# A change to a kernel

A Trainium2 kernel in raw Bass. Each change is traced through the code before it is run; then its result is given, and at the end why.

## The inputs

From the reference program:

~~~python
D_MODEL = 1024
BATCH = 1
SEQ = 2048
DEPTH = 1
N_MIXERS = 4
EPS = 1e-6
Q_BLOCK = 128
CHUNK = 64
ML_HEADS = 8
ML_DV = D_MODEL // ML_HEADS
ML_DQK = D_MODEL // (2 * ML_HEADS)
SB_HEADS = 16
SB_DH = D_MODEL // SB_HEADS
FX_HEADS = 16
FX_DH = D_MODEL // FX_HEADS
GLA_HEADS = 4
GLA_DK = D_MODEL // (2 * GLA_HEADS)
GLA_DV = D_MODEL // GLA_HEADS
GLA_RANK = 16
GLA_TAU = 16.0
D_FF = ((8 * D_MODEL + 3 * 256 - 1) // (3 * 256)) * 256
ML_IN = 2 * ML_HEADS * ML_DQK + 2 * ML_HEADS * ML_DV + 2 * ML_HEADS
SB_IN = 3 * SB_HEADS * SB_DH
FX_IN = 4 * FX_HEADS * FX_DH + FX_HEADS
GLA_IN = 2 * GLA_HEADS * GLA_DK + 2 * GLA_HEADS * GLA_DV + GLA_RANK
kernel_name = 'hybrid_mlstm_stickbreak_fox_gla_trunk'
_drawn_inputs = setup_inputs
def setup_inputs(seed: int = 0) -> dict:
    key = jax.random.key(seed)
    keys = jax.random.split(key, 26)
    f32 = jnp.float32
    def nrm(i, shape, scale):
        return jax.random.normal(keys[i], shape, f32) * scale
    n_ml = len(range(0, DEPTH, N_MIXERS))
    n_sb = len(range(1, DEPTH, N_MIXERS))
    n_fx = len(range(2, DEPTH, N_MIXERS))
    n_gla = len(range(3, DEPTH, N_MIXERS))
    d = D_MODEL
    ml_b_if = jnp.concatenate([
        jnp.broadcast_to(nrm(10, (n_ml, ML_HEADS), 0.1), (n_ml, ML_HEADS)),
        jnp.linspace(3.0, 6.0, ML_HEADS, dtype=f32)[None, :] + nrm(11, (n_ml, ML_HEADS), 0.1)], axis=-1)
    return {
        'x': nrm(0, (BATCH, SEQ, d), 1.0),
        'mix_norm_g': 1.0 + nrm(1, (DEPTH, d), 0.05),
        'ffn_norm_g': 1.0 + nrm(2, (DEPTH, d), 0.05),
        'ffn_w_gate': nrm(3, (DEPTH, d, D_FF), d ** -0.5),
        'ffn_w_up': nrm(4, (DEPTH, d, D_FF), d ** -0.5),
        'ffn_w_down': nrm(5, (DEPTH, D_FF, d), D_FF ** -0.5),
        'ml_w_in': nrm(6, (n_ml, d, ML_IN), d ** -0.5),
        'ml_b_if': ml_b_if,
        'ml_norm_g': 1.0 + nrm(7, (n_ml, ML_HEADS * ML_DV), 0.05),
        'ml_w_out': nrm(8, (n_ml, ML_HEADS * ML_DV, d), (ML_HEADS * ML_DV) ** -0.5),
        'sb_w_in': nrm(9, (n_sb, d, SB_IN), d ** -0.5),
        'sb_w_out': nrm(12, (n_sb, SB_HEADS * SB_DH, d), (SB_HEADS * SB_DH) ** -0.5),
        'fx_w_in': nrm(13, (n_fx, d, FX_IN), d ** -0.5),
        'fx_b_f': jnp.linspace(2.0, 5.0, FX_HEADS, dtype=f32)[None, :] + nrm(14, (n_fx, FX_HEADS), 0.1),
        'fx_q_norm_g': 1.0 + nrm(15, (n_fx, FX_DH), 0.05),
        'fx_k_norm_g': 1.0 + nrm(16, (n_fx, FX_DH), 0.05),
        'fx_w_out': nrm(17, (n_fx, FX_HEADS * FX_DH, d), (FX_HEADS * FX_DH) ** -0.5),
        'gla_w_in': nrm(18, (n_gla, d, GLA_IN), d ** -0.5),
        'gla_w_gate_up': nrm(19, (n_gla, GLA_RANK, GLA_HEADS * GLA_DK), GLA_RANK ** -0.5),
        'gla_b_gate': nrm(20, (n_gla, GLA_HEADS * GLA_DK), 0.1),
        'gla_norm_g': 1.0 + nrm(21, (n_gla, GLA_HEADS * GLA_DV), 0.05),
        'gla_w_out': nrm(22, (n_gla, GLA_HEADS * GLA_DV, d), (GLA_HEADS * GLA_DV) ** -0.5),
    }
def setup_inputs(seed=0):
    import zlib
    import numpy as np
    out = dict(_drawn_inputs(seed))
    spreads = {}
    factors = {}
    for name, (base, spread) in spreads.items():
        noise = np.random.default_rng([zlib.crc32(name.encode()), seed]).standard_normal(out[name].shape)
        drawn = base * np.exp(spread * noise) if base else spread * noise
        out[name] = jnp.asarray(drawn.astype(out[name].dtype))
    for name, factor in factors.items():
        out[name] = (out[name] * factor).astype(out[name].dtype)
    return out
~~~

## The kernel

This version passes the check below. Parts that the changes do not touch are left out, as marked.

~~~python
from contextlib import ExitStack
import concourse.bass as bass
from concourse import mybir
F32 = mybir.dt.float32
F32R = mybir.dt.float32r
BF16 = mybir.dt.bfloat16
ALU = mybir.AluOpType
ACT = mybir.ActivationFunctionType
AX_X = mybir.AxisListType.X
P = 128
D = 1024
SEQ = 2048
HEADS = 8
# ... lines 14 to 19 left out
TOK = SEQ // HALVES
TILES = TOK // P
NB = 512
TBS = TOK // NB
VW = DV + 1
BLOCKS = 24
GROUPS = FF // (2 * P)
MASKED = -1e30
FEED = ("P1", "P2", "P6", "P5", "P7", "P3", "P4")
DRAIN = ("P1", "P5", "P6", "P3", "P7", "P2", "P4")
STORED = ("P1", "P2", "P6", "P5", "P7", "P3", "P4")
ON_X = ("P1", "P6", "P7", "P4")
PG = BLOCKS // 2
PU = 7 * PG
PRING = 6
Q_GROUPS, V_GROUPS, O_GROUPS = range(0, 4), range(4, 8), range(8, 12)
NE = 7 * GROUPS
NF = 14 * GROUPS
# ... lines 38 to 44 stand in the diff
    ("B22", 0, 5, 4), ("B22", 5, 11, 8), ("B21", 0, 2, 8), ("B21", 10, 11, 10), ("B21", 2, 10, 12),
)
LOAD_AT = {6: 5, 7: 9, 8: 26, 9: 27, 10: 28}
def down_load_of(kind, n):
# ... lines 49 to 64 stand in the diff
    x_rows = x[0].rearrange("(t p) d -> t p d", p=P)
# ... lines 66 to 71 left out
    with ExitStack() as ctx:
# ... lines 73 to 80 left out
        def place(name, at, shape, dt):
            return nc.alloc_sbuf_tensor_at(name, shape, dt, offset=at)
# ... lines 83 to 87 left out
        KB = 1024
        r_u = region(64 * KB)
        r_v = region(TILES * HEADS * VW * 4)
        r_q = region(32 * KB)
# ... lines 92 to 101 left out
        gain1 = place("gain1", r_q + 12 * KB, [P, D], F32)
        t_rows0 = [place(f"t_rows0_{i}", r_u + (16 + 2 * i) * KB, [P, NB], F32) for i in range(3)]
        raw_first = place("raw_first", r_c + 24 * KB, [P, KD, 2 * P], F32)
# ... lines 105 to 112 stand in the diff
        cols = place("cols", r_a + 8 * KB, [P, TOK], F32)
        t0, t1, t2, t3 = [place(f"t{i}", r_v + (24 + 2 * i) * KB, [HEADS, NB], F32) for i in range(4)]
        t4 = place("t4", r_b + 12 * KB, [HEADS, NB], F32)
# ... lines 116 to 153 left out
        not_first = small("not_first", [HEADS, NB], BF16)
        if_raw = small("if_raw", [P, KD, 2 * HEADS])
        bias = small("bias", [P, 1])
        head_g = small("head_g", [P, HEADS])
        m_end = small("m_end", [HEADS, 1])
        m_prev = small("m_prev", [HEADS, TILES])
        nm_end = small("nm_end", [HEADS, TILES])
# ... lines 161 to 163 left out
        junk_at = region(2 * KB)
        junk = place("junk", junk_at, [P, D], BF16)
# ... lines 166 to 175 stand in the diff
        h_hbm = nc.dram_tensor("h_hbm", [SEQ // P, P, D], F32, kind="Internal").ap()
        proj_hbm = nc.dram_tensor("proj_hbm", [HALVES, 3, TILES, P, 8, P], F32, kind="Internal").ap()
        def banks(b, n=1):
            return ps[:, b:b + n, :].rearrange("p b n -> p (b n)")
        EPS_SET, IDENT_SET, PICK_SET, CONST_SET = 1, 3, 6, 12
# ... lines 181 to 196 left out
        bias_loaded = sem("bias_loaded")
        out_stored = sem("out_stored")
        last_stored = sem("last_stored")
        const_pool = sem("const_pool")
        const_dve = sem("const_dve")
        prep_done = sem("prep_done")
# ... lines 203 to 210 left out
        xn_done = sem("xn_done")
        t_made = sem("t_made")
        t_made_pool = sem("t_made_pool")
        turned = sem("turned")
        op_hi_done = sem("op_hi_done")
        op_lo_done = sem("op_lo_done")
        if_hi_done = sem("if_hi_done")
        if_lo_done = sem("if_lo_done")
        if_done = sem("if_done")
        p_summed = sem("p_summed")
        p_hi_done = sem("p_hi_done")
        p_lo_done = sem("p_lo_done")
        p_fed = sem("p_fed")
        p_act = sem("p_act")
        p_dve = sem("p_dve")
        o_step = sem("o_step")
        o_gated = sem("o_gated")
        gate_dve = sem("gate_dve")
        gate_act = sem("gate_act")
# ... lines 230 to 268 left out
        drained = sem("drained")
        added = sem("added")
        quad_done = sem("quad_done")
        def past(count):
            return count + 1
# ... lines 274 to 287 left out
        def proj_source(g, q):
# ... lines 289 to 292 left out
            return {"P1": raw[g % 2][:, lower, first], "P2": raw[g % 2][:, upper, first],
                    "P6": raw[g % 2][:, lower, first], "P5": raw[g % 2][:, lower, second],
                    "P7": raw[g % 2][:, lower, second], "P3": raw[g % 2][:, upper, first],
                    "P4": raw[g % 2][:, upper, second]}[FEED[q]]
        def x_slot(h, i):
            if i == 7:
# ... lines 299 to 307 stand in the diff
            if n < 4 and stage:
                return (0, 2)[n % 2]
            return (4, 6)[n % 2]
        def unit_read(stage, n):
            b = unit_bank(stage, n)
            part = "A" if n < 4 else part_of(stage, n)
# ... lines 314 to 317 left out
            return four(banks(b))
        def unit_home(stage, n, lo):
# ... lines 320 to 326 stand in the diff
            if part == "B":
                return t23_op[:, :, lo, :, now]
            return t4_op[:, p, lo, :, :]
        def rows_of(stage, i):
            h, second = stage // 2, stage % 2
            if not second:
# ... lines 333 to 344 stand in the diff
            group(0, 0)
# ... lines 346 to 497 left out
        def _(pool):
# ... lines 499 to 518 left out
            def sum_late(stage, p):
                late = rows_of(stage, 4 + p)
                _, t2r, t4r = t_rows(stage, p)
                made = stage * 8 + 2 * p
                pool.wait_ge(t_made, made + 1)
                nc.gpsimd.tensor_tensor(late[:, 0:NB], late[:, NB:D], late[:, 0:NB], ALU.subtract)\
                    .then_inc(t_made_pool, 1)
                pool.wait_ge(t_made, made + 2)
                early = rows_of(stage, p)
                nc.gpsimd.tensor_tensor(t4r, early[:, NB:D], t2r, ALU.subtract).then_inc(t_made_pool, 1)
# ... lines 529 to 534 stand in the diff
                if h == 0:
                    for row, first in ((0, 0), (32, HEADS)):
                        pool.dma_start(bias[row:row + HEADS, :],
                                       b_if[0, first:first + HEADS].rearrange("(p a) -> p a", a=1))\
# ... lines 539 to 547 stand in the diff
                def store_block(g, k):
# ... lines 549 to 634 left out
        def _(act):
# ... lines 636 to 643 left out
            def norm1_sum(h, i):
                slot, count = x_slot(h, i)
                act.wait_ge(x_loaded[slot], count)
                n = 2 * h * TILES + i
                if i >= 2:
                    act.wait_ge(xn_done, n - 1)
                norm_sum(n, x_in[slot][:, :], junk[:, :])
            def op_hi(stage, n):
                act.wait_ge(turned, stage * OP_UNITS + n + 1)
                nc.scalar.copy(unit_home(stage, n, 0), unit_read(stage, n)).then_inc(op_hi_done, 1)
            def proj_hi(h, n):
                g, q = unit_of(n)
                if g < 2 and q < 2:
                    act.wait_ge(first_loaded[g], h * 16 + 16)
# ... lines 658 to 664 stand in the diff
                if g in (2, 3):
                    nc.scalar.mul(out_, in_, float(DQK) ** -0.5).then_inc(p_hi_done, 1)
                else:
                    nc.scalar.copy(out_, in_).then_inc(p_hi_done, 1)
            act.wait_ge(const_pool, EPS_SET)
            for h in range(HALVES):
                st = 2 * h
                def split_if():
                    act.wait_ge(if_loaded, 16)
# ... lines 674 to 718 stand in the diff
                    if step == 0:
                        act.wait_ge(gate_dve, g + 5)
                        nc.scalar.activation(t2[:, :], t2[:, :], ACT.Exp).then_inc(gate_act, 1)
                        act.wait_ge(gate_act, a + 1)
# ... lines 723 to 737 left out
                def keep_unit(g, q):
# ... lines 739 to 747 left out
                    if q == 3:
                        nc.scalar.copy(k[2][:, :], banks(v_bank)).then_inc(p_act, 1)
                    if q == 6 and g in O_GROUPS:
# ... lines 751 to 756 stand in the diff
                    if k != 3:
                        act.wait_ge(p_dve, dve_at(h, g, i + 1))
# ... lines 759 to 761 left out
                        act.wait_ge(o_step, step + 2)
                    else:
                        act.wait_ge(p_act, act_at(h, g, 4))
# ... lines 765 to 779 stand in the diff
# ... lines 780 to 783 left out
# ... lines 784 to 792 stand in the diff
# ... lines 793 to 963 left out
        def _(dve):
# ... lines 965 to 981 left out
            def norm1_rows(h, i):
                if i == 0:
                    dve.wait_ge(gain_loaded, h * 32 + 16)
                    dve.sem_inc(dve_passed, 1)
                x = x_in[x_slot(h, i)[0]]
                norm_rows(2 * h * TILES + i, x[:, :], gain1[:, :], x[:, :])
            def sum_early(stage, p):
                early, late = rows_of(stage, p), rows_of(stage, 4 + p)
                t1r, t2r, _ = t_rows(stage, p)
                dve.wait_ge(xn_done, stage * TILES + 4 + p + 1)
                if stage % 2 or p:
                    dve.wait_ge(turned, stage * OP_UNITS + p + 1)
                nc.vector.tensor_tensor(t1r, late[:, 0:NB], early[:, 0:NB], ALU.subtract).then_inc(t_made, 1)
                dve.wait_ge(t_made, stage * 8 + 2 * p + 1)
                nc.vector.tensor_tensor(t2r, late[:, NB:D], t1r, ALU.subtract).then_inc(t_made, 1)
            def op_lo(stage, n):
                dve.wait_ge(op_hi_done, stage * OP_UNITS + n + 1)
                nc.vector.tensor_tensor(unit_home(stage, n, 1), unit_read(stage, n),
                                        unit_home(stage, n, 0).bitcast(F32), ALU.subtract).then_inc(op_lo_done, 1)
            def proj_lo(h, n):
                g, q = unit_of(n)
                dve.wait_ge(p_hi_done, h * PU + n + 1)
                out_, in_, hi = four(pring[n % PRING][:, 1, :]), proj_source(g, q), four(pring[n % PRING][:, 0, :].bitcast(F32))
                if g in (2, 3):
                    nc.vector.scalar_tensor_tensor(out=out_, in0=in_, scalar=float(DQK) ** -0.5, in1=hi,
                                                   op0=ALU.mult, op1=ALU.subtract).then_inc(p_lo_done, 1)
                else:
                    nc.vector.tensor_tensor(out_, in_, hi, ALU.subtract).then_inc(p_lo_done, 1)
# ... lines 1010 to 1029 stand in the diff
                    dve.wait_ge(p_lo_done, h * PU + unit_at(g, 3) + 1)
                    nc.vector.tensor_tensor(w[:, lower, second], w[:, upper, second], w[:, lower, first], ALU.subtract)\
                        .then_inc(p_summed, 1)
            def add_product(h, i):
                bank = 4 if DRAIN[i] in ON_X else 0
# ... lines 1035 to 1050 left out
            for h in range(HALVES):
                st = 2 * h
                def split_if():
                    dve.wait_ge(if_hi_done, h + 1)
                    if_parts = if_w[:, :, :].rearrange("p k (a c) -> p k a c", c=32)
                    nc.vector.tensor_tensor(if_parts[:, :, 2:4, 0:HEADS],
# ... lines 1057 to 1062 stand in the diff
                    op_lo(0, 0)
                    norm1_rows(0, 2)
# ... lines 1065 to 1071 left out
                    proj_lo(0, 1)
                    norm1_rows(0, 5)
# ... lines 1074 to 1206 stand in the diff
                            .then_inc(colt_kept, 1)
# ... lines 1208 to 1458 left out
                for e in range(3, NE):
                    drain_lo(e)
                    if e >= GROUPS + 2 and (e - 2) % GROUPS == 0:
                        add_product(h, (e - 2) // GROUPS - 1)
# ... lines 1463 to 1470 stand in the diff
                    add_product(h, 6)
        @block.tensor
        def _(pe):
# ... lines 1474 to 1484 left out
            def turn_unit(stage, n):
# ... lines 1486 to 1495 left out
                if n < 4:
                    pe.wait_ge(xn_done, stage * TILES + n + 1)
                    rows = rows_of(stage, n)
# ... lines 1499 to 1505 stand in the diff
                if part == "A":
                    pe.wait_ge(t_made, made + 1)
                    turn_four(t1r, bank)
                    last = turn_four(rows[:, NB:D], bank + 1)
# ... lines 1510 to 1522 left out
            def moved(kind, part, k):
                if kind == "P4":
                    return t4_op[:, :, part, k, :]
                return moving[kind][part][:, k, :]
            start_at_one(pe, drained)
# ... lines 1528 to 1538 stand in the diff
                        pe.wait_ge(p_dve, dve_at(h, g - 3, 3))
                    if kind == "P6":
                        pe.wait_ge(p_act, act_at(h, g, 1))
# ... lines 1542 to 1545 left out
                    if kind == "P3":
                        pe.wait_ge(p_act, act_at(h, g, 3))
                    if kind == "P4":
# ... lines 1549 to 1555 stand in the diff
                        pe.matmul(banks(bank), w[:, 0, now], moved(kind, 0, k), start=False, stop=False,
# ... lines 1557 to 1563 stand in the diff
                    for k in range(KD):
                        steps += [(k, u_lo[:, t, k, :]), (k, u_hi[:, t, k, :])]
# ... lines 1566 to 1572 stand in the diff
                        turn_unit(0, n)
# ... lines 1574 to 1605 stand in the diff
                            last = pe.transpose(ps[:, 6 + c // 4, (c % 4) * P:(c % 4) * P + P], cols[:, tile_cols(c)],
                                                ident[:, :])
                        last.then_inc(colt_turned, 1)
                def spread(c):
                    now = tile_cols(c)
# ... lines 1611 to 1822 left out
~~~

## The check

Each version is built for the chip and then run in the instruction-level simulator with its race detector on. The run must end, and the outputs must be finite and agree with the reference within bounds. A version can fail by a data race, a semaphore race, a deadlock, NaN or inf, wrong values, a read of memory that it has not written, or a refusal by the build. The simulator fills memory that was never written with NaN and refuses most reads of bytes that still belong to an earlier tile. The race detector takes semaphore waits and drains, with what follows from them, as order. Queue order serves between TensorE's matmuls and transposes, except in the row-tile case below; on another engine it does not order a compute instruction's write after an earlier compute instruction's read, whatever the distance. It also counts as data races, when nothing orders them, two engines on one PSUM bank and 32-partition quadrant, reads included; two matmuls from different row tiles of one tiling mode into one bank and quadrant; and two Pool instructions in which different Q7 cores both read or both write the same 16 partitions, the cores being counted from each operand's start partition. A wait on an engine's compute instruction covers its earlier compute instructions. Most reads of SBUF or PSUM bytes last written under another tensor's name are refused, padding included.

## Change 1, to the kernel above

~~~diff
--- before.py
+++ after.py
@@ -38,7 +38,15 @@
 RING = 7
 OP_UNITS = 16
 ROWS_AT = {36: 0, 39: 1, 42: 2, 46: 3, 50: 4, 54: 5, 58: 6, 71: 7}
-SUMS_AT = 52
+SUMS_AT = {52: 0, 71: 1, 73: 2, 75: 3}
+FIRST_UNITS = [("B", 0), ("C", 0), ("B", 1), ("B", 2), ("B", 3), ("A", 0), ("A", 1), ("A", 2), ("A", 3), ("C", 1),
+               ("C", 2), ("C", 3)]
+GATE_DVE = (0, 0, 8, 9, 10, 11, 12, 13, 14, 18)
+GATE_ACT = (0, 13, 15)
+GATE_NEXT = 16
+GATE_NEXT_DVE = (20, 21)
+GATE_NEXT_ACT = 22
+COLT_AT = 38
 TURN_AT = 69
 DOWN_LOADS = (
     ("B11", 0, 4, 2), ("B11", 4, 8, 2), ("B11", 8, 11, 4), ("B12", 0, 4, 6), ("B12", 4, 8, 6), ("B12", 8, 11, 10),
@@ -49,16 +57,19 @@
     return next(i for i, (k, a, b, _) in enumerate(DOWN_LOADS) if k == kind and a <= n < b)
 def unit_at(g, q):
     if g < 2:
-        return 2 * g + q if q < 2 else 2 + 5 * g + q
+        return 2 * g + q if q < 2 else 4 + g if q == 2 else 3 + 4 * g + q
     return 7 * g + q
 def unit_of(n):
     return next((g, q) for g in range(PG) for q in range(7) if unit_at(g, q) == n)
 def act_at(h, g, i):
-    n = (g + 1 if i == 1 else 3 * g + i + 1) if g < 2 else 4 * g + i
+    n = (2 * i - 1 + g if i < 3 else 2 + 2 * g + i) if g < 2 else 4 * g + i
     return h * 4 * PG + n
 def dve_at(h, g, i):
     n = (g + 1 if i == 1 else 2 * g + i + 1) if g < 2 else 3 * g + i
     return h * 3 * PG + n
+def sum_at(h, g, i):
+    n = (2 * g + i if i < 3 else 2 + 2 * g + i) if g < 2 else 4 * g + i
+    return h * 4 * PG + n
 def made_of(i, part=0):
     return i if i < 4 else 4 + 3 * (i - 4) + part
 def mlstm_layer(nc, x, mix_norm_g, ffn_norm_g, w_gate, w_up, w_down, w_in, b_if, norm_g, w_out, out):
@@ -105,8 +116,8 @@
         pring_at = [r_a + 12 * KB, r_q + 8 * KB, r_b + 8 * KB, r_q, r_q + 4 * KB, r_q + 12 * KB]
         pring = [place(f"pring{i}", at, [P, 2, NB], F32R) for i, at in enumerate(pring_at)]
         raw = [place(f"raw{s}", at, [P, KD, 2 * P], F32) for s, at in enumerate((r_b, r_v + 16 * KB))]
-        pkept = [[place(f"pkept{s}_{i}", r_q + (16 + 8 * s + 2 * i) * KB, [P, NB], F32) for i in range(4)]
-                 for s in range(2)]
+        pkept = [[place(f"pkept{s}_{i}", r_q + at * KB, [P, NB], F32) for i, at in enumerate(ats)]
+                 for s, ats in enumerate(((20, 22, 16, 18), (24, 26, 28, 30)))]
         if_w = place("if_w", r_b + 12 * KB, [P, KD, P], F32R)
         negm = place("negm", r_a, [P, TOK], F32R)
         wint = place("wint", r_a + 4 * KB, [P, TOK], F32R)
@@ -166,10 +177,8 @@
         hv = small("hv", [P, 10, HEADS])
         assert top[0] <= nc.sbuf_usable_end, (top[0], nc.sbuf_usable_end)
         pick_src = place("pick_src", r_q, [P, HEADS, P], F32)
-        t2_spare = [place(f"t2_spare{i}", at, [P, NB], F32) for i, at in
-                    enumerate((r_v + 24 * KB, r_v + 26 * KB, junk_at))]
-        t2_first = [[t_rows0[1], t2_spare[0], t2_spare[1], t2_spare[2]],
-                    [t_rows0[1], t2_spare[2], t2_spare[0], t2_spare[1]]]
+        t2_first = [t_rows0[1]] + [place(f"t2_first{i}", r_u + at * KB, [P, NB], F32) for i, at in
+                                   enumerate((22, 48, 50))]
         t2_second = [place(f"t2_second{i}", r_q + (16 + 2 * i) * KB, [P, NB], F32) for i in range(4)]
         ps = ctx.enter_context(nc.psum_tensor("ps", [P, 8, NB], F32))
         ops_hbm = nc.dram_tensor("ops_hbm", [HALVES, 7, GROUPS, P, NB], F32, kind="Internal").ap()
@@ -299,9 +308,9 @@
                 return (7, 16) if h == 0 else (0, 48)
             return (i, h * 16 + 16)
         def part_of(stage, n):
-            return ("BCA", "ABC")[stage % 2][(n - 4) % 3]
-        def unit_for(stage, i, part):
-            return made_of(i, ("BCA", "ABC")[stage % 2].index(part))
+            return FIRST_UNITS[n - 4][0] if stage % 2 == 0 else "ABC"[(n - 4) % 3]
+        def pair_of(stage, n):
+            return FIRST_UNITS[n - 4][1] if stage % 2 == 0 else (n - 4) // 3
         def unit_bank(stage, n):
             if stage % 2:
                 return (2, 6, 4, 2)[n] if n < 4 else (6, 4)[n % 2]
@@ -320,7 +329,7 @@
             u = u_lo if lo else u_hi
             if n < 4:
                 return u[:, 0, :, n * P:n * P + P]
-            p, part = (n - 4) // 3, part_of(stage, n)
+            p, part = pair_of(stage, n), part_of(stage, n)
             now = slice(p * P, p * P + P)
             if part == "A":
                 return u[:, 1, :, now]
@@ -333,12 +342,14 @@
                 return x_in[x_slot(h, i)[0]]
             return res[:, i, :] if i < 6 else xn2[7 - i]
         def t_rows(stage, p):
-            h, second = stage // 2, stage % 2
+            second = stage % 2
             if not second and p == 0:
                 return t_rows0[0][:, :], t_rows0[1][:, :], t_rows0[2][:, :]
             early = rows_of(stage, p)
-            t2r = t2_second[p] if second else t2_first[h][p]
+            t2r = t2_second[p] if second else t2_first[p]
             return early[:, 0:NB], t2r[:, :], early[:, NB:D]
+        def gate_bank(t):
+            return 7 if t else 1
         def tile_cols(c):
             return slice(c * P, c * P + P)
         def groups_in_turn(engine, group):
@@ -529,6 +540,8 @@
             for h in range(HALVES):
                 st = 2 * h
                 if h:
+                    for p in range(1, 4):
+                        sum_late(st, p)
                     pool.wait_ge(e_lo_done, past(h * NE))
                     pool.wait_ge(drained, past(h * NE))
                 nc.gpsimd.memset(if_w[:, :, :].bitcast(F32), 0.0).then_inc(prep_done, 1)
@@ -539,9 +552,8 @@
                             .then_inc(bias_loaded, 16)
                     pool.dma_start(head_g[:, :], norm_g[0].rearrange("(h p) -> p h", p=P),
                                    allow_slow_non_contiguous=True).then_inc(bias_loaded, 16)
-                    sum_late(st, 0)
-                for p in range(1, 4):
-                    sum_late(st, p)
+                    for p in range(4):
+                        sum_late(st, p)
                 pool.wait_ge(turned, st * OP_UNITS + OP_UNITS)
                 for tile in (cols[:, :], negm[:, :].bitcast(F32), wint[:, :].bitcast(F32)):
                     nc.gpsimd.memset(tile, 0.0).then_inc(prep_done, 1)
@@ -658,7 +670,7 @@
                 elif q in (0, 1, 6):
                     act.wait_ge(raw_loaded[g % 2], h * 96 + 16 * (g // 2) + 16)
                 else:
-                    act.wait_ge(p_summed, h * 4 * PG + 4 * g + {2: 2, 3: 2, 4: 4, 5: 3}[q])
+                    act.wait_ge(p_summed, sum_at(h, g, {2: 2, 3: 2, 4: 4, 5: 3}[q]))
                 if n >= PRING:
                     act.wait_ge(p_fed, h * PU + n - PRING + 1)
                 out_, in_ = four(pring[n % PRING][:, 0, :]), proj_source(g, q)
@@ -674,45 +686,6 @@
                     act.wait_ge(prep_done, h * 4 + 1)
                     nc.scalar.copy(if_w[:, :, :].rearrange("p k (a c) -> p k a c", c=32)[:, :, 0:2, 0:HEADS],
                                    if_raw[:, :, :].rearrange("p k (a c) -> p k a c", a=2)).then_inc(if_hi_done, 1)
-                if h == 0:
-                    nc.scalar.preload_act_table_set("natural_log_exp_and_others")
-                    norm1_sum(0, 0)
-                    norm1_sum(0, 1)
-                    op_hi(0, 0)
-                    norm1_sum(0, 2)
-                    op_hi(0, 1)
-                    norm1_sum(0, 3)
-                    op_hi(0, 2)
-                    proj_hi(0, 0)
-                    norm1_sum(0, 4)
-                    op_hi(0, 3)
-                    proj_hi(0, 1)
-                    norm1_sum(0, 5)
-                    proj_hi(0, 2)
-                    proj_hi(0, 3)
-                    split_if()
-                    norm1_sum(0, 6)
-                    op_hi(0, 4)
-                    op_hi(0, 5)
-                    norm1_sum(0, 7)
-                    op_hi(0, 6)
-                else:
-                    act.wait_ge(drained, past(h * NE - 2))
-                    proj_hi(h, 0)
-                    proj_hi(h, 1)
-                    act.wait_ge(drained, past(h * NE - 1))
-                    proj_hi(h, 2)
-                    proj_hi(h, 3)
-                    act.wait_ge(drained, past(h * NE))
-                    act.wait_ge(p_lo_done, h * PU + 4)
-                    op_hi(st, 4)
-                    act.wait_ge(out_stored, h * 96)
-                    act.wait_ge(last_stored, h * 64)
-                    op_hi(st, 5)
-                    op_hi(st, 6)
-                    split_if()
-                for n in range(7, OP_UNITS):
-                    op_hi(st, n)
                 def gate_part(t, step):
                     g, a = (2 * h + t) * 14, (2 * h + t) * 7
                     now = slice(t * NB, t * NB + NB)
@@ -751,6 +724,66 @@
                         nc.scalar.activation(k[3][:, :], banks(x_bank), ACT.Exp, scale=-1.0).then_inc(p_act, 1)
                     elif q == 6:
                         nc.scalar.copy(k[3][:, :], banks(x_bank)).then_inc(p_act, 1)
+                def keep_first(g, q):
+                    act.wait_ge(turned, st * OP_UNITS + {(0, 0): 5, (1, 0): 7, (0, 2): 10, (1, 2): 11}[g, q])
+                    keep_unit(g, q)
+                if h == 0:
+                    nc.scalar.preload_act_table_set("natural_log_exp_and_others")
+                    norm1_sum(0, 0)
+                    norm1_sum(0, 1)
+                    op_hi(0, 0)
+                    norm1_sum(0, 2)
+                    op_hi(0, 1)
+                    norm1_sum(0, 3)
+                    op_hi(0, 2)
+                    proj_hi(0, 0)
+                    norm1_sum(0, 4)
+                    op_hi(0, 3)
+                    proj_hi(0, 1)
+                    norm1_sum(0, 5)
+                    proj_hi(0, 2)
+                    proj_hi(0, 3)
+                    split_if()
+                    norm1_sum(0, 6)
+                    op_hi(0, 4)
+                    norm1_sum(0, 7)
+                    op_hi(0, 5)
+                    keep_first(0, 0)
+                    op_hi(0, 6)
+                    keep_first(1, 0)
+                else:
+                    act.wait_ge(drained, past(h * NE - 2))
+                    proj_hi(h, 0)
+                    proj_hi(h, 1)
+                    act.wait_ge(drained, past(h * NE - 1))
+                    proj_hi(h, 2)
+                    proj_hi(h, 3)
+                    act.wait_ge(drained, past(h * NE))
+                    act.wait_ge(p_lo_done, h * PU + 4)
+                    op_hi(st, 4)
+                    act.wait_ge(out_stored, h * 96)
+                    op_hi(st, 5)
+                    keep_first(0, 0)
+                    op_hi(st, 6)
+                    split_if()
+                    keep_first(1, 0)
+                op_hi(st, 7)
+                op_hi(st, 8)
+                proj_hi(h, 4)
+                op_hi(st, 9)
+                op_hi(st, 10)
+                act.wait_ge(xn_done, st * TILES + TILES)
+                proj_hi(h, 5)
+                keep_first(0, 2)
+                op_hi(st, 11)
+                op_hi(st, 12)
+                keep_first(1, 2)
+                proj_hi(h, 6)
+                op_hi(st, 13)
+                proj_hi(h, 7)
+                gate_part(0, 0)
+                op_hi(st, 14)
+                op_hi(st, 15)
                 def sigmoid(g, i, k):
                     step = h * 28 + 7 * (g - 8) + 2 * i
                     tile = pkept[g % 2][k][:, :]
@@ -765,15 +798,10 @@
                         nc.scalar.activation(tile, tile, ACT.Ln, bias=1.0).then_inc(o_step, 1)
                         act.wait_ge(o_step, step + 1)
                     nc.scalar.activation(tile, tile, ACT.Exp, scale=-1.0).then_inc(o_gated, 1)
-                keep_unit(0, 0)
-                keep_unit(1, 0)
-                proj_hi(h, 4)
-                proj_hi(h, 5)
-                for n in range(6, 10):
-                    proj_hi(h, n)
-                for n in range(4, PU):
+                for n in range(2, PU):
                     g, q = unit_of(n)
-                    keep_unit(g, q)
+                    if n >= 6:
+                        keep_unit(g, q)
                     if n + PRING < PU:
                         proj_hi(h, n + PRING)
                     if g in O_GROUPS:
@@ -784,9 +812,11 @@
                         if q == 6:
                             sigmoid(g, 2, 1)
                             sigmoid(g, 3, 3)
+                    if n == GATE_NEXT_ACT:
+                        gate_part(1, 0)
                     for t in range(2):
-                        for step, at in enumerate((7, 9, 11)):
-                            if n == at + 8 * t:
+                        for step in (1, 2):
+                            if n == GATE_ACT[step] + GATE_NEXT * t:
                                 gate_part(t, step)
                 def split_out(jj, k):
                     s = k // 4
@@ -1010,20 +1040,19 @@
             def proj_sums(h, g, step):
                 w = raw[g % 2]
                 lower, upper, first, second = slice(0, 4), slice(4, 8), slice(0, P), slice(P, 2 * P)
-                at = h * 4 * PG + 4 * g
                 if step == 0:
                     dve.wait_ge(raw_loaded[g % 2], h * 96 + 16 * (g // 2) + 16)
                     nc.vector.tensor_tensor(w[:, lower, second], w[:, lower, second], w[:, upper, second], ALU.add)\
                         .then_inc(p_summed, 1)
                     if g >= 2:
                         dve.wait_ge(p_lo_done, h * PU + unit_at(g, 0) + 1)
-                    dve.wait_ge(p_summed, at + 1)
+                    dve.wait_ge(p_summed, sum_at(h, g, 1))
                     nc.vector.tensor_tensor(w[:, lower, first], w[:, lower, second], w[:, lower, first], ALU.subtract)\
                         .then_inc(p_summed, 1)
                 if step == 1:
                     if g >= 2:
                         dve.wait_ge(p_lo_done, h * PU + unit_at(g, 1) + 1)
-                    dve.wait_ge(p_summed, at + 2)
+                    dve.wait_ge(p_summed, sum_at(h, g, 2))
                     nc.vector.tensor_tensor(w[:, upper, first], w[:, upper, first], w[:, lower, first], ALU.subtract)\
                         .then_inc(p_summed, 1)
                 if step == 2:
@@ -1057,6 +1086,78 @@
                                             if_raw[:, :, :].rearrange("p k (a c) -> p k a c", a=2),
                                             if_parts[:, :, 0:2, 0:HEADS].bitcast(F32), ALU.subtract)\
                         .then_inc(if_lo_done, 1)
+                def per_chunk(tile):
+                    return tile.rearrange("p (c t) -> p c t", t=P)
+                def gate_part(t, step):
+                    g, a = (2 * h + t) * 14, (2 * h + t) * 7
+                    now = slice(t * NB, t * NB + NB)
+                    some = slice(4 * t, 4 * t + 4)
+                    if step == 0:
+                        dve.wait_ge(bias_loaded, 48)
+                        dve.wait_ge(const_pool, CONST_SET)
+                        dve.wait_ge(if_done, 2 * h + t + 1)
+                        if t:
+                            dve.wait_ge(gate_act, a)
+                        pre = banks(gate_bank(t))
+                        for row, tile in ((0, t0), (32, t1)):
+                            nc.vector.tensor_scalar(tile[:, :], pre[row:row + HEADS, :], bias[row:row + HEADS, 0:1],
+                                                    None, ALU.add).then_inc(gate_dve, 1)
+                    if step == 1:
+                        pre = banks(gate_bank(t))
+                        dve.wait_ge(gate_dve, g + 2)
+                        for row, tile in ((64, t0), (96, t1)):
+                            nc.vector.tensor_tensor(tile[:, :], pre[row:row + HEADS, :], tile[:, :], ALU.add)\
+                                .then_inc(gate_dve, 1)
+                        dve.wait_ge(gate_dve, g + 4)
+                        nc.vector.scalar_tensor_tensor(out=t2[:, :], in0=t1[:, :], scalar=-1.0, in1=t1[:, :],
+                                                       op0=ALU.mult, op1=ALU.min).then_inc(gate_dve, 1)
+                    if step == 2:
+                        dve.wait_ge(gate_act, a + 2)
+                        nc.vector.scalar_tensor_tensor(out=t1[:, :], in0=t1[:, :], scalar=0.0, in1=t2[:, :],
+                                                       op0=ALU.min, op1=ALU.subtract).then_inc(gate_dve, 1)
+                    if step == 3:
+                        dve.wait_ge(gate_dve, g + 6)
+                        nc.vector.tensor_tensor_scan(t3[:, :], t1[:, :], t0[:, :], m_end[:, 0:1], ALU.add, ALU.max)\
+                            .then_inc(gate_dve, 1)
+                    if step == 4:
+                        nc.vector.tensor_tensor_scan(t4[:, :], not_first[:, :], t1[:, :], 0.0, ALU.mult, ALU.add)\
+                            .then_inc(gate_dve, 1)
+                    if step == 5:
+                        dve.wait_ge(gate_dve, g + 8)
+                        dve.wait_ge(prep_done, h * 4 + 4)
+                        nc.vector.tensor_tensor(cols[0:HEADS, now], t0[:, :], t4[:, :], ALU.subtract)\
+                            .then_inc(gate_dve, 1)
+                    if step == 6:
+                        dve.wait_ge(gate_dve, g + 9)
+                        nc.vector.tensor_tensor(t4[:, :], t4[:, :], t3[:, :], ALU.subtract).then_inc(gate_dve, 1)
+                        dve.wait_ge(gate_dve, g + 10)
+                        nc.vector.tensor_copy(m_prev[:, 4 * t:4 * t + 1], m_end[:, 0:1])
+                        nc.vector.tensor_copy(m_prev[:, 4 * t + 1:4 * t + 4], per_chunk(t3[:, :])[:, 0:3, P - 1])
+                        dve.drain()
+                        nc.vector.tensor_copy(m_end[:, 0:1], t3[:, NB - 1:NB])
+                    if step == 7:
+                        nc.vector.tensor_tensor(per_chunk(t2[:, :]), per_chunk(t4[:, :]),
+                                                m_prev[:, some].unsqueeze(2).broadcast_to([HEADS, 4, P]), ALU.add)\
+                            .then_inc(gate_dve, 1)
+                        nc.vector.tensor_copy(nm_end[:, some], per_chunk(t4[:, :])[:, :, P - 1])
+                        dve.drain()
+                    if step == 8:
+                        nc.vector.tensor_tensor(per_chunk(t0[:, :]), per_chunk(cols[0:HEADS, now]),
+                                                nm_end[:, some].unsqueeze(2).broadcast_to([HEADS, 4, P]), ALU.add)\
+                            .then_inc(gate_dve, 1)
+                    if step == 9:
+                        dve.wait_ge(gate_act, a + 7)
+                        nc.vector.tensor_tensor(negm[32:32 + HEADS, now], t4[:, :], negm[0:HEADS, now].bitcast(F32),
+                                                ALU.subtract).then_inc(gate_dve, 1)
+                        nc.vector.tensor_tensor(wint[32:32 + HEADS, now], t2[:, :], wint[0:HEADS, now].bitcast(F32),
+                                                ALU.subtract).then_inc(gate_dve, 1)
+                def add_unit(g, q):
+                    k = pkept[g % 2]
+                    x_bank, v_bank = 2 * (g % 3), 2 * (g % 3) + 1
+                    kept_, bank, after = {1: (0, v_bank, 1), 4: (2, x_bank, 3), 5: (1, v_bank, 2)}[q]
+                    dve.wait_ge(p_fed, h * PU + unit_at(g, q) + 1)
+                    dve.wait_ge(p_act, act_at(h, g, after))
+                    nc.vector.tensor_tensor(k[kept_][:, :], banks(bank), k[kept_][:, :], ALU.add).then_inc(p_dve, 1)
                 if h == 0:
                     norm1_rows(0, 0)
                     norm1_rows(0, 1)
@@ -1074,133 +1175,73 @@
                     sum_early(0, 1)
                     proj_lo(0, 2)
                     proj_lo(0, 3)
+                    op_lo(0, 4)
+                    norm1_rows(0, 6)
                     split_if()
-                    norm1_rows(0, 6)
-                    op_lo(0, 4)
+                    op_lo(0, 5)
                     sum_early(0, 2)
-                    op_lo(0, 5)
+                    add_unit(0, 1)
                     norm1_rows(0, 7)
                     op_lo(0, 6)
                     sum_early(0, 3)
+                    add_unit(1, 1)
+                    proj_sums(0, 0, 0)
+                    op_lo(0, 7)
+                    proj_sums(0, 1, 0)
+                    op_lo(0, 8)
+                    proj_lo(0, 4)
+                    op_lo(0, 9)
                 else:
                     proj_lo(h, 0)
-                    sum_early(st, 1)
                     proj_lo(h, 1)
+                    add_product(h - 1, 6)
                     proj_lo(h, 2)
                     proj_lo(h, 3)
-                    add_product(h - 1, 6)
                     op_lo(st, 4)
                     op_lo(st, 5)
+                    split_if()
+                    add_unit(0, 1)
                     op_lo(st, 6)
-                    split_if()
-                    dve.wait_ge(out_stored, h * 96)
-                    dve.wait_ge(last_stored, h * 64)
-                    sum_early(st, 2)
-                    sum_early(st, 3)
-                op_lo(st, 7)
-                op_lo(st, 8)
-                op_lo(st, 9)
-                proj_sums(h, 0, 0)
+                    proj_sums(h, 0, 0)
+                    add_unit(1, 1)
+                    op_lo(st, 7)
+                    op_lo(st, 8)
+                    proj_lo(h, 4)
+                    op_lo(st, 9)
+                    proj_sums(h, 1, 0)
                 op_lo(st, 10)
+                proj_lo(h, 5)
                 op_lo(st, 11)
                 op_lo(st, 12)
+                gate_part(0, 0)
+                proj_lo(h, 6)
+                gate_part(0, 1)
+                op_lo(st, 13)
                 proj_sums(h, 0, 1)
-                op_lo(st, 13)
+                proj_sums(h, 0, 2)
+                proj_lo(h, 7)
                 op_lo(st, 14)
                 op_lo(st, 15)
-                def per_chunk(tile):
-                    return tile.rearrange("p (c t) -> p c t", t=P)
-                def gate_part(t, step):
-                    g, a = (2 * h + t) * 14, (2 * h + t) * 7
-                    now = slice(t * NB, t * NB + NB)
-                    some = slice(4 * t, 4 * t + 4)
-                    if step == 0:
-                        dve.wait_ge(bias_loaded, 48)
-                        dve.wait_ge(const_pool, CONST_SET)
-                        dve.wait_ge(if_done, 2 * h + t + 1)
-                        if t:
-                            dve.wait_ge(gate_act, a)
-                        pre = banks(5 + t)
-                        for row, tile in ((0, t0), (32, t1)):
-                            nc.vector.tensor_scalar(tile[:, :], pre[row:row + HEADS, :], bias[row:row + HEADS, 0:1],
-                                                    None, ALU.add).then_inc(gate_dve, 1)
-                        dve.wait_ge(gate_dve, g + 2)
-                        for row, tile in ((64, t0), (96, t1)):
-                            nc.vector.tensor_tensor(tile[:, :], pre[row:row + HEADS, :], tile[:, :], ALU.add)\
-                                .then_inc(gate_dve, 1)
-                        dve.wait_ge(gate_dve, g + 4)
-                        nc.vector.scalar_tensor_tensor(out=t2[:, :], in0=t1[:, :], scalar=-1.0, in1=t1[:, :],
-                                                       op0=ALU.mult, op1=ALU.min).then_inc(gate_dve, 1)
-                    if step == 1:
-                        dve.wait_ge(gate_act, a + 2)
-                        nc.vector.scalar_tensor_tensor(out=t1[:, :], in0=t1[:, :], scalar=0.0, in1=t2[:, :],
-                                                       op0=ALU.min, op1=ALU.subtract).then_inc(gate_dve, 1)
-                        dve.wait_ge(gate_dve, g + 6)
-                        nc.vector.tensor_tensor_scan(t3[:, :], t1[:, :], t0[:, :], m_end[:, 0:1], ALU.add, ALU.max)\
-                            .then_inc(gate_dve, 1)
-                        nc.vector.tensor_tensor_scan(t4[:, :], not_first[:, :], t1[:, :], 0.0, ALU.mult, ALU.add)\
-                            .then_inc(gate_dve, 1)
-                        dve.wait_ge(gate_dve, g + 8)
-                        dve.wait_ge(prep_done, h * 4 + 4)
-                        nc.vector.tensor_tensor(cols[0:HEADS, now], t0[:, :], t4[:, :], ALU.subtract)\
-                            .then_inc(gate_dve, 1)
-                        dve.wait_ge(gate_dve, g + 9)
-                        nc.vector.tensor_tensor(t4[:, :], t4[:, :], t3[:, :], ALU.subtract).then_inc(gate_dve, 1)
-                        dve.wait_ge(gate_dve, g + 10)
-                        nc.vector.tensor_copy(m_prev[:, 4 * t:4 * t + 1], m_end[:, 0:1])
-                        nc.vector.tensor_copy(m_prev[:, 4 * t + 1:4 * t + 4], per_chunk(t3[:, :])[:, 0:3, P - 1])
-                        dve.drain()
-                        nc.vector.tensor_copy(m_end[:, 0:1], t3[:, NB - 1:NB])
-                        nc.vector.tensor_tensor(per_chunk(t2[:, :]), per_chunk(t4[:, :]),
-                                                m_prev[:, some].unsqueeze(2).broadcast_to([HEADS, 4, P]), ALU.add)\
-                            .then_inc(gate_dve, 1)
-                        nc.vector.tensor_copy(nm_end[:, some], per_chunk(t4[:, :])[:, :, P - 1])
-                        dve.drain()
-                        nc.vector.tensor_tensor(per_chunk(t0[:, :]), per_chunk(cols[0:HEADS, now]),
-                                                nm_end[:, some].unsqueeze(2).broadcast_to([HEADS, 4, P]), ALU.add)\
-                            .then_inc(gate_dve, 1)
-                    if step == 2:
-                        dve.wait_ge(gate_act, a + 7)
-                        nc.vector.tensor_tensor(negm[32:32 + HEADS, now], t4[:, :], negm[0:HEADS, now].bitcast(F32),
-                                                ALU.subtract).then_inc(gate_dve, 1)
-                        nc.vector.tensor_tensor(wint[32:32 + HEADS, now], t2[:, :], wint[0:HEADS, now].bitcast(F32),
-                                                ALU.subtract).then_inc(gate_dve, 1)
-                def add_unit(g, q):
-                    k = pkept[g % 2]
-                    x_bank, v_bank = 2 * (g % 3), 2 * (g % 3) + 1
-                    kept_, bank, after = {1: (0, v_bank, 1), 4: (2, x_bank, 3), 5: (1, v_bank, 2)}[q]
-                    dve.wait_ge(p_fed, h * PU + unit_at(g, q) + 1)
-                    dve.wait_ge(p_act, act_at(h, g, after))
-                    nc.vector.tensor_tensor(k[kept_][:, :], banks(bank), k[kept_][:, :], ALU.add).then_inc(p_dve, 1)
-                add_unit(0, 1)
-                proj_lo(h, 4)
-                proj_lo(h, 5)
-                proj_sums(h, 0, 2)
-                proj_lo(h, 6)
-                proj_lo(h, 7)
-                add_unit(1, 1)
-                proj_lo(h, 8)
-                proj_sums(h, 1, 0)
-                proj_sums(h, 1, 1)
-                proj_lo(h, 9)
-                for n in range(4, PU):
+                for n in range(2, PU):
                     g, q = unit_of(n)
-                    if q in (1, 4, 5):
+                    if n >= 6 and q in (1, 4, 5):
                         add_unit(g, q)
                     if n + PRING < PU:
                         proj_lo(h, n + PRING)
                         g, q = unit_of(n + PRING)
                         if q == 0:
                             proj_sums(h, g, 0)
-                        if q == 1:
+                        if q == (3 if g == 1 else 1):
                             proj_sums(h, g, 1)
                         if q == 3:
                             proj_sums(h, g, 2)
+                    if n in GATE_NEXT_DVE:
+                        gate_part(1, GATE_NEXT_DVE.index(n))
                     for t in range(2):
-                        for step, at in enumerate((6, 8, 11)):
-                            if n == at + 8 * t:
+                        for step in range(2, 10):
+                            if n == GATE_DVE[step] + GATE_NEXT * t:
                                 gate_part(t, step)
-                    if n == 24:
+                    if n == COLT_AT + 2:
                         dve.wait_ge(colt_turned, h + 1)
                         nc.vector.tensor_copy(colt[:, :, :],
                                               ps[:, 6:8, :].rearrange("p b (c n) -> p (b c) n", n=P)[:, :, 0:72])\
@@ -1463,8 +1504,8 @@
                     if h + 1 < HALVES:
                         if e in ROWS_AT:
                             norm1_rows(h + 1, ROWS_AT[e])
-                        if e == SUMS_AT:
-                            sum_early(2 * (h + 1), 0)
+                        if e in SUMS_AT:
+                            sum_early(2 * (h + 1), SUMS_AT[e])
                         if TURN_AT <= e < TURN_AT + 4:
                             op_lo(2 * (h + 1), e - TURN_AT)
                 if h + 1 == HALVES:
@@ -1499,7 +1540,7 @@
                     turn_four(rows[:, 0:NB], bank)
                     turn_four(rows[:, NB:D], bank + 1).then_inc(turned, 1)
                     return
-                p, part = (n - 4) // 3, part_of(stage, n)
+                p, part = pair_of(stage, n), part_of(stage, n)
                 rows = rows_of(stage, 4 + p)
                 t1r, t2r, t4r = t_rows(stage, p)
                 made, made_pool = stage * 8 + 2 * p, stage * 8 + 2 * p
@@ -1528,11 +1569,12 @@
             pe.wait_ge(const_pool, IDENT_SET)
             for h in range(HALVES):
                 st = 2 * h
-                def project(n):
+                def project(n, k0=0, k1=4):
                     g, q = unit_of(n)
                     kind = FEED[q]
                     bank = 2 * (g % 3) + (0 if kind in ON_X else 1)
-                    pe.wait_ge(p_lo_done, h * PU + n + 1)
+                    if k0 == 0:
+                        pe.wait_ge(p_lo_done, h * PU + n + 1)
                     if kind == "P1" and g >= 3:
                         pe.wait_ge(p_act, act_at(h, g - 3, 4))
                     if kind == "P2" and g >= 3:
@@ -1549,7 +1591,7 @@
                         pe.wait_ge(p_dve, dve_at(h, g, 2))
                     fresh = kind in ("P1", "P2", "P5")
                     w = pring[n % PRING]
-                    for k in range(4):
+                    for k in range(k0, k1):
                         now = slice(k * P, k * P + P)
                         pe.matmul(banks(bank), w[:, 0, now], moved(kind, 1, k), start=(fresh and k == 0), stop=False,
                                   skip_group_check=True)
@@ -1557,7 +1599,8 @@
                                   skip_group_check=True)
                         last = pe.matmul(banks(bank), w[:, 1, now], moved(kind, 0, k), start=False, stop=(k == 3),
                                          skip_group_check=True)
-                    last.then_inc(p_fed, 1)
+                    if k1 == 4:
+                        last.then_inc(p_fed, 1)
                 def gates(t):
                     pe.wait_ge(if_lo_done, h + 1)
                     steps = []
@@ -1566,7 +1609,7 @@
                         if t and k < 4:
                             steps += [(k, u_lo[:, 0, k, :]), (k, u_hi[:, 0, k, :])]
                     for i, (k, m) in enumerate(steps):
-                        last = pe.matmul(banks(5 + t), if_w[:, k, :], m, start=(i == 0), stop=(i == len(steps) - 1))
+                        last = pe.matmul(banks(gate_bank(t)), if_w[:, k, :], m, start=(i == 0), stop=(i == len(steps) - 1))
                     last.then_inc(if_done, 1)
                 if h == 0:
                     for n in range(4):
@@ -1574,32 +1617,51 @@
                     pe.wait_ge(op_lo_done, 4)
                 else:
                     pe.wait_ge(op_lo_done, st * OP_UNITS + 4)
-                project(0)
+                project(0, 0, 2)
                 if h:
                     pe.wait_ge(added, past(h * 16 - 2))
                 turn_unit(st, 4)
+                project(0, 2, 4)
                 if h:
                     pe.wait_ge(added, past(h * 16))
                 turn_unit(st, 5)
-                project(1)
-                turn_unit(st, 6)
-                turn_unit(st, 7)
-                project(2)
+                project(1, 0, 2)
+                if h:
+                    turn_unit(st, 6)
+                project(1, 2, 4)
+                project(2, 0, 2)
+                if h == 0:
+                    turn_unit(st, 6)
+                project(2, 2, 4)
+                if h:
+                    turn_unit(st, 7)
+                project(3, 0, 2)
+                project(3, 2, 4)
+                pe.wait_ge(p_dve, dve_at(h, 0, 1))
+                gates(0)
+                if h == 0:
+                    turn_unit(st, 7)
                 turn_unit(st, 8)
                 turn_unit(st, 9)
-                project(3)
+                pe.wait_ge(op_lo_done, st * OP_UNITS + 9)
+                project(4, 0, 2)
                 turn_unit(st, 10)
+                project(4, 2, 4)
                 turn_unit(st, 11)
+                project(5, 0, 2)
                 turn_unit(st, 12)
+                project(5, 2, 4)
                 turn_unit(st, 13)
+                pe.wait_ge(op_lo_done, st * OP_UNITS + 13)
+                gates(1)
                 turn_unit(st, 14)
-                gates(0)
                 turn_unit(st, 15)
-                pe.wait_ge(op_lo_done, st * OP_UNITS + OP_UNITS)
-                gates(1)
-                for n in range(4, PU):
+                pe.wait_ge(gate_dve, 2 * h * 14 + 5)
+                for n in range(6, PU):
+                    if n == unit_at(0, 6):
+                        pe.wait_ge(op_lo_done, st * OP_UNITS + OP_UNITS)
                     project(n)
-                    if n == 22:
+                    if n == COLT_AT:
                         pe.wait_ge(gate_act, (2 * h + 2) * 7)
                         pe.wait_ge(gate_dve, (2 * h + 2) * 14)
                         for c in range(TILES):
~~~

### Trace

1. Hunks in order.
- Constants and index maps: `SUMS_AT`, `FIRST_UNITS`, `GATE_*`, `unit_at`, `act_at`, new `sum_at`.
- `pkept` addresses are permuted in r_q. `t2_first` moves from r_v and junk to r_u+22, 48, 50 KB.
- `part_of`/`pair_of` give a new unit order. `gate_bank` is 1 and 7 instead of 5 and 6.
- Pool: for h=1 `sum_late` moves ahead of the drain waits. For h=0 it stays after the `if_w` memset.
- ACT: `proj_hi`, `op_hi`, `keep_first` and gate parts are interleaved; `last_stored` is no longer awaited here.
- DVE: gate work is split into ten steps; `add_unit` and `proj_sums` move; h=1 `sum_early` moves to e=71, 73, 75.
- PE: projections are split in two, and the gates move earlier.

2. Counts. `unit_at` for g<2 gives 0,1,4,6,7,8,9 and 2,3,5,10,11,12,13, a bijection on 0..13. `p_act` order is (0,0),(1,0),(0,2),(1,2),(0,3),(0,6),(1,3),(1,6), and `act_at` gives 1,3,5,6 and 2,4,7,8. `p_dve` is 1,3,4 and 2,5,6, unchanged. `p_summed`: step 0 of groups 0 and 1 makes 1..4, then 5,6, then 7,8 at n=4. `sum_at` agrees. Prepared units 0..7 meet the loop's n+6=8 at n=2. All close.

3. Ring slots: does `proj_hi(h,5)` overwrite `gain1` (both at r_q+12 KB)? `act.wait_ge(xn_done, st * TILES + TILES)` stands just before it, so all eight normalised rows are done. Closed.

4. Gate banks. Does `gates(0)` overwrite bank 1 while add (0,1) reads it? PE waits `p_dve` at `dve_at(h, 0, 1)`. Project(6) reuses bank 1 after `gate_dve` ≥ 28h+5, which is two increments of step 0 plus three of step 1, past the last reads of `pre`.
`gates(1)` uses bank 7 and waits for 13 finished units (n=0..12). Unit 13 lies at base bank 6 but is ("C",1), and the C read falls through to `four(banks(b))`, one bank. Unit 11, A in banks 6 and 7, is covered by 13. Closed.

5. Does `t4` (r_b+12 KB), which shares bytes with `if_w`, get written during `gates(1)`? Step 4 runs at n=10. Before it, `add_unit(0,4)` waits for `p_fed` of unit 7, issued by PE after `gates(1)`. A wait on an engine's compute instruction covers its earlier compute instructions. Gate counts 2,5,6,7,8,9,10,11,12,14 match the waits, and t=1 starts at n=20, after step 9 at n=18. Closed.

6. Deadlock, h=0. `add_unit(0,1)` needs `p_fed` 2 and `p_act` 1; project(1) stands before unit 6 on PE, and `keep_first(0,0)` needs turned 5. `add_unit(1,1)` needs `p_fed` 4 and `p_act` 2; DVE has already issued `op_lo(0,6)` and `sum_early(0,3)`. PE waits for `op_lo_done` 13 before `gates(1)`; DVE reaches `op_lo` 12 before `gate_part(0,0)`, which needs only `gates(0)`. No cycle in the printed lines.

7. New homes of t2. `unit_home` for A writes `u[:, 1, :, now]`. The indices `u[:,t,k,:]`, with two t, eight k and 512 fp32 words, make 32 KiB for each of hi and lo, which fits the 64 KiB r_u. The old `t_rows0` at 16, 18, 20 KB and the new 22, 48, 50 KB fit the t=1 halves of the two operands (16..32 and 48..64). The declaration of u is left out; the sizes and the new B-before-A order support this reading. `t2_first[3]` at r_u+50 KB would then be row k=1 of one operand's t=1 half, and A0 writes 128 columns of every k.

8. Who reads `t2_first[3]`? PE does in the B unit, and Pool does in `sum_late(0,3)`: `nc.gpsimd.tensor_tensor(t4r, early[:, NB:D], t2r, ALU.subtract).then_inc(t_made_pool, 1)`, the eighth increment. `FIRST_UNITS` puts B0,C0,B1,B2,B3 at n=4..8 and A0 at n=9. B3's PE read precedes A0 in program order and is covered through `turned`.

9. Does anything order Pool's eighth instruction before A0's write by `op_lo(0,9)`? That op waits for `op_hi_done` 10, which follows `turned` 10. In the printed lines PE's unit A0 waits only `pe.wait_ge(t_made, made + 1)`. The B and C waits are left out. By its data B3 needs t2 from DVE and t3, Pool's seventh instruction; t4 is what C3 needs, now n=15. A wait for 7 covers Pool 1..6 but not 8. PE's project(0..3) and `gates(0)` hang on `p_lo_done`, `p_dve` and `if_lo_done`. DVE before `op_lo(0,9)` has no printed wait that covers Pool's `sum_late`: of `prep_done`, which reaches it through ACT's `split_if`, the first h=0 increment precedes `sum_late`.

10. Does the same hold for h=1? There `sum_late` stands before `memset(if_w)...then_inc(prep_done, 1)`, and ACT's `split_if` waits `prep_done` ≥ h*4+1. DVE's `split_if` follows through `if_hi_done`, ahead of `op_lo(st,9)`. Closed for h=1. For h=0 the memset comes first, so that road does not exist.

11. Was this covered before? The old t2 spares lay at r_v+24/26 KB and in junk, outside the u operand. There A0 followed C0, so p=0's t4 was finished before A0 wrote; the other pairs' t2 did not share A's home. The new layout drops that protection for p=3. Pools 1..6 stay covered by B3's need for the seventh.

12. Other places. h=1 writes of t2 at r_u+22, 48 and 50 KB from e=71 depend on left-out residents of r_u. The dropped `last_stored` wait depends on left-out stores. Neither settles anything.

13. Forecast. The arithmetic, banks and gate splitting hold. The leading fault is in the first half: Pool's read of `t2_first[3]` for t4 against DVE's write of unit A0 into the same bytes, with no printed order between them. The Trainium skill says in its architecture page that engines run in parallel and meet only through semaphores, so program positions on Pool and DVE give nothing. A left-out stronger wait in B's turn could close it; the printed lines point to a data race.

Verdict before the run: it fails with a data race (chance of passing: 36 in 100).

### Result

The version failed with a data race.

~~~text
RaceCondition: Single-core race (core 0)
WRITE(u_lo_50) without proper synchronization with prior op READ(t2_first2_211) which is Pool instruction #29, but this WRITE is only synchronized with Pool instructions through #28.
Prior Instruction I-990 :  PL TensorTensor wait:S[t_made]>=8 out=[dt.float32@x_in3_56_set+512:[[1024, 128], [1, 512]]] in=[dt.float32@x_in3_56_set+512:[[1024, 128], [1, 512]], dt.float32@t2_first2_211_set:[[512, 128], [1, 512]]] op=AluOpType.subtract  update:S[t_made_pool]++1
Current Instruction I-5488 : DVE TensorTensor wait:S[op_hi_done]>=10 out=[dt.float32r@u_lo_50_set+4096:[[8192, 128], [512, 8], [1, 128]]] in=[dt.float32@ps_set+3072:[[4096, 128], [1, 1024]], dt.float32@u_hi_49_set+4096:[[8192, 128], [512, 8], [1, 128]]] op=AluOpType.subtract  update:S[op_lo_done]++1
~~~

## Trying a fix

Steps 8 and 9 found this. Pool instruction #29, `wait:S[t_made]>=8`, reads `t2_first2_211`; `op_lo(0, 9)` overwrites it in `u_lo_50`, ordered only through #28. DVE needs the eighth `t_made_pool` first; a DVE wait suffices, since the `u_hi` homes' Pool reads are older.

~~~diff
--- before.py
+++ after.py
@@ -1191,4 +1191,5 @@
                     op_lo(0, 8)
                     proj_lo(0, 4)
+                    dve.wait_ge(t_made_pool, 8)
                     op_lo(0, 9)
                 else:
~~~

The wait orders Pool's eighth increment before the write of `u_lo`. Pool's `t_made` 8 comes from `sum_early(0, 3)`, which DVE issues earlier, so no cycle appears, and Pool's ninth increment needs a later `t_made`. No count or space changes. The main risk is a second race that this one hid, likely in the second half around the moved `t2_first` tiles or the dropped `last_stored` wait. Chance of passing: 77 in 100.

The patched version passed the check.

The run confirms that the DVE wait for `t_made_pool` 8 closes the race without a deadlock or a second fault; the patched version was not run on a chip. The patch cures the fault and gives up only DVE's freedom to start `op_lo(0, 9)`, and the DVE work queued behind it, before Pool's last t4 subtraction of that stage has finished. That the `u_hi` homes need no wait rests partly on `u`'s left-out declaration. For h=1, `prep_done` and `if_hi_done` already give the order.

## Why change 1 failed

The rule comes from the check's text and the message: a write needs semaphore order after an earlier read by another engine. Before the change, pair 3's t2 lay in junk or `r_v`, outside A0's home, so A0's write could not meet that read. A chip is exposed too: the Trainium skill's architecture page says engines run in parallel and synchronise only through semaphores, so t4 could use overwritten t2 (not run).

The trace in hindsight. The trace's forecast was right. Steps 7 to 9 decided it: the address, the late C3, and the eighth Pool increment outside the chain. The message settles the doubt about a stronger left-out B wait, and the patched version's pass bears the cause out.

Step 6 is false where it says that `gate_part(0,0)` "needs only `gates(0)`": it also waits for `bias_loaded` 48 and `const_pool` `CONST_SET` (12).

Steps 4 (`unit_read`'s fall-through for C), 7 (`u`'s declaration), 9 (B's waits) and 12 rested on left-out lines; the message's offset and strides support step 7.

To carry over. When scratch moves into an operand's future home or the unit order changes, list every reader of the scratch on every engine, and check that the first overwriting write is ordered after each of them, by its own wait, through a chain of waits or, for a reader on its own engine, by an explicit drain, not just after the reader that feeds an earlier unit.
